# A change to a kernel

A Trainium2 kernel in Tile. Each change is traced through the code before it is run; then its result is given, and at the end why.

## The inputs

From the reference program:

~~~python
D_MODEL = 1024
BATCH = 1
SEQ = 256
DEPTH = 4
DEC_BATCH = 1
DEC_SEQ = 64
PAST_LEN = 256
CHUNK = 64
N_MIXERS = 3
N_RET = (DEPTH + 2) // 3
N_POOL = (DEPTH + 1) // 3
N_ATT = DEPTH // 3
D_FF = 2816
EPS = 1e-6
RET_HEADS = 4
RET_DK = D_MODEL // RET_HEADS
RET_DV = 2 * D_MODEL // RET_HEADS
ROPE_BASE = 10000.0
POOL_WINDOWS = (2, 4, 8, 16)
POOL_GROUPS = 4
POOL_GC = D_MODEL // POOL_GROUPS
POOL_BUF = 15
ATT_HEADS = 16
ATT_HD = D_MODEL // ATT_HEADS
LEFT_CHUNKS = 8
BAND_ROWS = LEFT_CHUNKS * CHUNK
REL_MIN = -(CHUNK - 1)
REL_MAX = 256
REL_SIZE = REL_MAX - REL_MIN + 1
NEG_INF = -1e30
kernel_name = 'hybrid_streaming_encoder_step'
F32 = jnp.float32
_drawn_inputs = setup_inputs
def setup_inputs(seed: int = 0) -> dict:
    key = jax.random.key(seed)
    ks = jax.random.split(key, 26)
    def nrm(k, shape, scale):
        return jax.random.normal(k, shape, F32) * scale
    wc = min(BAND_ROWS, PAST_LEN)
    d = D_MODEL
    return {
        'x_prompt': nrm(ks[0], (BATCH, SEQ, d), 1.0),
        'x_sample': nrm(ks[1], (DEC_BATCH, DEC_SEQ, d), 1.0),
        'c_prompt': nrm(ks[2], (BATCH, d), 1.0),
        'c_sample': nrm(ks[3], (DEC_BATCH, d), 1.0),
        'state_ret': nrm(ks[4], (N_RET, DEC_BATCH, RET_HEADS, RET_DK, RET_DV), 0.5),
        'state_pool': nrm(ks[5], (N_POOL, DEC_BATCH, POOL_BUF, d), 1.0),
        'cache_att_k': nrm(ks[6], (N_ATT, DEC_BATCH, wc, ATT_HEADS, ATT_HD), 1.0),
        'cache_att_v': nrm(ks[7], (N_ATT, DEC_BATCH, wc, ATT_HEADS, ATT_HD), 1.0),
        'norm_g': 1.0 + nrm(ks[8], (DEPTH, 3, d), 0.02),
        'ada_w': nrm(ks[9], (DEPTH, d, 9 * d), 0.5 * d ** -0.5),
        'ada_b': nrm(ks[10], (DEPTH, 9 * d), 0.02),
        'ffn1_w_in': nrm(ks[11], (DEPTH, d, 2 * D_FF), d ** -0.5),
        'ffn1_w_out': nrm(ks[12], (DEPTH, D_FF, d), D_FF ** -0.5),
        'ffn2_w_in': nrm(ks[13], (DEPTH, d, 2 * D_FF), d ** -0.5),
        'ffn2_w_out': nrm(ks[14], (DEPTH, D_FF, d), D_FF ** -0.5),
        'ret_w_in': nrm(ks[15], (N_RET, d, 6 * d), d ** -0.5),
        'ret_w_out': nrm(ks[16], (N_RET, 2 * d, d), (2 * d) ** -0.5),
        'ret_gn_g': 1.0 + nrm(ks[17], (N_RET, RET_HEADS, RET_DV), 0.02),
        'pool_w': nrm(ks[18], (N_POOL, POOL_GROUPS, POOL_GC, POOL_GC), POOL_GC ** -0.5),
        'pool_b': nrm(ks[19], (N_POOL, d), 0.02),
        'pool_scale': 1.0 + nrm(ks[20], (N_POOL, d), 0.02),
        'att_w_qkv': nrm(ks[21], (N_ATT, d, 3 * d), d ** -0.5),
        'att_w_o': nrm(ks[22], (N_ATT, d, d), d ** -0.5),
        'att_q_g': 1.0 + nrm(ks[23], (N_ATT, ATT_HD), 0.02),
        'att_k_g': 1.0 + nrm(ks[24], (N_ATT, ATT_HD), 0.02),
        'att_rel_bias': nrm(ks[25], (N_ATT, ATT_HEADS, REL_SIZE), 0.5),
    }
def setup_inputs(seed=0):
    import zlib
    import numpy as np
    out = dict(_drawn_inputs(seed))
    spreads = {}
    factors = {'cache_att_k': 2.8, 'ret_gn_g': 8.0, 'pool_b': 4.746, 'pool_scale': 8.0, 'att_q_g': 8.0}
    for name, (base, spread) in spreads.items():
        noise = np.random.default_rng([zlib.crc32(name.encode()), seed]).standard_normal(out[name].shape)
        drawn = base * np.exp(spread * noise) if base else spread * noise
        out[name] = __import__('jax').numpy.asarray(drawn.astype(out[name].dtype))
    for name, factor in factors.items():
        out[name] = (out[name] * factor).astype(out[name].dtype)
    return out
~~~

## The kernel

This version passes the check below. Parts that the changes do not touch are left out, as marked.

~~~python
import heapq
from collections import deque
from contextlib import ExitStack
import numpy as np
import concourse.bass as bass
import concourse.tile as tile
from concourse import mybir
from concourse._compat import with_exitstack
F32 = mybir.dt.float32
F32R = mybir.dt.float32r
I32 = mybir.dt.int32
AF = mybir.ActivationFunctionType
ALU = mybir.AluOpType
AX = mybir.AxisListType
PSUM = bass.MemoryType.PSUM
P = 128
D = 1024
KT = D // P
NP_, NS = 256, 64
NT = NP_ + NS
SEQS = ((0, NP_), (NP_, NT))
TOKT = ((0, 128), (128, 256), (256, 320))
FULLT = ((0, 128), (128, 256), (192, 320))
NB = NT + 2
NPOOL = NB + 16
XW, TW = 352, 336
DEPTH = 4
DFF = 2816
FT = DFF // P
EPS = 1e-6
RH, RDK, RDV = 4, 256, 512
WINDOWS = (2, 4, 8, 16)
NBUF = 15
NPAIR = 8
HD = 64
REL_MIN, REL_MAX = -63, 256
NEG = -1e30
GAMMA = [1.0 - 2.0 ** (-5.0 - h) for h in range(RH)]
SUBS = []
for _i in range(DEPTH):
    SUBS += [("ffn1", _i), (("ret", "pool", "att")[_i % 3], _i), ("ffn2", _i)]
PE_STEP = 1
ROOM_IN = {"ffn": 0.70, "poo": 0.0, "att": 0.0}
ROOM_NORM = 0.2
ROOM_OUT = {"ffn": 0.6, "ret": 0.5, "poo": 0.0, "att": 0.3}
ROOM_RET = (1, 0, 0, 0, 0, 0, 0, 0, 0, 1, 2, 0)
AHEAD = 3
NRAW, NTWIN, NWIDE = 6, 24, 2
NSPLIT = AHEAD + 1
NORMED_FROM, NORMED_STEP = 8, 2
STAT_AT, SPREAD_AT = 5, 8
RET_DELAYS = (7, 8, 8, 4, 5, 8, 13, 2, 18, 14, 2, 20)
ATT_DELAYS = (3, 6, 8, 10, 12, 13, 14, 15)
ATT_GAP, V_DELAY = 3, 5
RET_EARLY, ATT_EARLY = (9,), (4,)
ATT_LATE = 5
JOINT = tuple((m, kt, h) for kt in range(6) for m, h in ((0, (0, 1)), (1, (0, 1)), (2, (0,))))
JOINT += tuple((m, kt, h) for m, h in ((0, (0, 1)), (1, (0, 1)), (2, (0,))) for kt in (6, 7))
JOINT += tuple((2, kt, (1,)) for kt in range(KT))
def sub_tiles(kind, layer):
    j = layer // 3
    out = []
    if kind in ("ffn1", "ffn2"):
        wi, wo = kind + "_w_in", kind + "_w_out"
        joint = kind == "ffn2" and layer % 3 == 1
        steps = tuple((m, kt, (0, 1)) for m in range(3 if joint else 0, FT) for kt in range(KT))
        for m, kt, halves in (JOINT if joint else ()) + steps:
            out += [(wi, layer, kt, i * DFF + m * P) for i in halves]
        for m in range(KT):
            for kt in range(FT):
                out.append((wo, layer, kt, m * P))
    elif kind == "ret":
        for h in range(RH):
            for base, n, w in ((0, 2, RDK), (D, 2, RDK), (2 * D, 4, RDV), (4 * D, 4, RDV)):
                for m in range(n):
                    for kt in range(KT):
                        out.append(("ret_w_in", j, kt, base + h * w + m * P))
        out += [("ret_w_out", j, kt, m * P) for m, kt in out_order(4 * RH, RET_EARLY)]
    elif kind == "pool":
        for g in range(4):
            for kt in range(2):
                for m in range(2):
                    out.append(("pool_w", (j, g), kt, m * P))
    else:
        for hp, part in att_columns():
            for base in ((0, D), (2 * D,))[part]:
                for kt in range(KT):
                    out.append(("att_w_qkv", j, kt, base + hp * P))
        out += [("att_w_o", j, kt, m * P) for m, kt in out_order(NPAIR, ATT_EARLY)]
    return out
def out_order(nk, early):
    cuts = (0, *early, nk)
    out = [(m, kt) for a, b in zip(cuts, cuts[1:]) for m in range(4) for kt in range(a, b)]
    return out + [(m, kt) for m in range(4, KT) for kt in range(nk)]
def att_columns():
    out = [(0, 0), (1, 0), (0, 1), (1, 1)]
    for hp in range(2, NPAIR):
        out += [(hp, 0)] if hp >= ATT_LATE else [(hp, 0), (hp, 1)]
    return out + [(hp, 1) for hp in range(ATT_LATE, NPAIR)]
def chunk_starts(subs):
    starts, n = [], 0
    for kind, layer in subs:
        starts.append(n)
        n += len(sub_tiles(kind, layer)) // 8
    return starts, n
def ada_plan(subs):
    starts, total = chunk_starts(subs)
    due, room = {}, [0.0] * total
    for n, (kind, layer) in enumerate(subs):
        w_in = {"ffn1": 44, "ffn2": 44, "ret": 48, "att": 24, "pool": 0}[kind]
        size = len(sub_tiles(kind, layer)) // 8
        due[3 * n + 2] = starts[n] + w_in
        if n + 1 < len(subs):
            due[3 * n + 3] = starts[n] + max(w_in, size - 3)
            due[3 * n + 4] = starts[n] + w_in
        for c in range(size):
            if 3 <= c < size - 2:
                own = ROOM_IN if c < w_in else ROOM_OUT
                room[starts[n] + c] = ROOM_RET[c % 12] if kind == "ret" and c < w_in else own[kind[:3]]
                if kind[:3] == "ffn" and c < 2 * NORMED_FROM:
                    room[starts[n] + c] = ROOM_NORM
    order = sorted(due, key=lambda v: (due[v], v))
    got = np.concatenate([[0.0], np.cumsum(room)])
    plan = {}
    on_pe, done = [], 0
    for v in order:
        if got[due[v] - 2] >= done + KT:
            for t in range(KT):
                done += 1
                c = max(1, int(np.searchsorted(got, done - 1e-6)) - 1)
                plan.setdefault(c, []).append(("d", v, t))
        else:
            on_pe.append(v)
    at = 1.0
    for i, v in enumerate(on_pe):
        rest = min((due[u] - 2 - at) / (KT / PE_STEP * (k + 1)) for k, u in enumerate(on_pe[i:]))
        for kt in range(0, KT, PE_STEP):
            plan.setdefault(int(at), []).append(("a", v, kt))
            at += max(0.0, rest)
    return plan
def ada_layout(subs):
    return {v: what for todo in ada_plan(subs).values() for what, v, _ in todo} | {0: "a", 1: "a"}
class Consts:
    def __init__(self):
        self.at, self.parts, self.n = {}, [], 0
    def add(self, name, a):
        a = np.asarray(a, np.float32).reshape(P, -1)
        self.at[name] = (self.n, self.n + a.shape[1])
        self.parts.append(a)
        self.n += a.shape[1]
def constants():
    c = Consts()
    c.add("ident", np.eye(P))
    blk = np.zeros((P, 2))
    blk[:64, 0] = 1.0
    blk[64:, 1] = 1.0
    c.add("blk", blk)
    c.add("ones", np.ones((P, 1)))
    own = (np.arange(P) >= NP_ - NPOOL + P) & (np.arange(P) < NT - NPOOL + P)
    c.add("own", own)
    c.add("rest", ~own)
    return c
# ... lines 163 to 179 left out
def windows():
    out = np.zeros((P, 4, 448))
    for g, w in enumerate(WINDOWS):
        for i in range(NP_):
            for p in range(max(0, i - w + 1), i + 1):
                r, c = (p, i) if p < P else (p - P, 256 + i - P)
                out[r, g, c] = 1.0 / min(i + 1, w) - (p == i)
        first = P - NPOOL
        for i in range(NS):
            c = 384 + i
            for p in range(i - w + 1, i + 1):
                row = first + NP_ + p if p >= 0 else first + NB + NBUF + p
                out[row, g, c] = 1.0 / w - (p == i)
            out[first + NT + 1, g, c] = min(i + 1, w) / w - 1.0
    return out.astype(np.float32)
CONSTS, TABLES = constants(), tables()
class Stream:
    def __init__(self, k, subs):
        self.k, self.nc = k, k.nc
        self.plan = ada_plan(subs)
        _, self.total = chunk_starts(subs)
        self.units = [("a", 1, kt) for kt in range(KT)]
        self.units += [("a", 0, kt) for kt in range(6)] + [("m", 0)] + [("a", 0, kt) for kt in range(6, 8)]
# ... lines 203 to 215 left out
    def load(self):
        if self.next_load >= len(self.units):
            return
        u = self.units[self.next_load]
        self.next_load += 1
        t = self.k.raw.tile([P, 1024], F32, tag="raw", name="raw")
        src = self.k.wmain[u[1]] if u[0] == "m" else self.k.wada[u[1], u[2]]
        self.nc.sync.dma_start(out=t, in_=src)
        self.loaded.append((u, t))
    def take(self, u):
        got, t = self.loaded.popleft()
        assert got == u, (got, u)
        return t
    def split_hi(self, c):
        if c < self.total:
            t = self.take(("m", c))
            hi = self.k.split.tile([P, 1024], F32R, tag="hi", name="hi")
            self.nc.scalar.activation(out=hi, in_=t, func=AF.Copy)
            self.split_t[c] = [hi, t]
    def split_lo(self, c):
        if c < self.total:
            hi, t = self.split_t[c]
            lo = self.k.split.tile([P, 1024], F32R, tag="lo", name="lo")
            self.nc.vector.tensor_tensor(out=lo, in0=t, in1=hi.bitcast(F32), op=ALU.subtract)
            self.load()
            self.split_t[c][1] = lo
    def next_tile(self):
        return self.next_tiles(1)
# ... lines 244 to 259 left out
        hi, lo = self.split_t[self.chunk]
# ... lines 261 to 263 left out
class Kernel:
    def __init__(self, ctx, tc, a, subs):
        self.tc, self.nc, self.a = tc, tc.nc, a
        self.subs = subs
        self.wmain, self.wada = a["wmain"], a["wada"]
        self.now, self.queued, self.queue = 0, 0, []
        self.rx_at = 0
        self.unfinished = self.hid = None
        one = self.one = ctx.enter_context(tc.tile_pool(name="one", bufs=1))
        self.raw = ctx.enter_context(tc.tile_pool(name="raw", bufs=NRAW))
        self.split = ctx.enter_context(tc.tile_pool(name="split", bufs=NSPLIT))
        self.mod = ctx.enter_context(tc.tile_pool(name="mod", bufs=4))
        self.small = ctx.enter_context(tc.tile_pool(name="small", bufs=2))
        self.twin = ctx.enter_context(tc.tile_pool(name="twin", bufs=NTWIN))
        self.wide = ctx.enter_context(tc.tile_pool(name="wide", bufs=NWIDE))
        self.mm = ctx.enter_context(tc.tile_pool(name="mm", bufs=2, space=PSUM))
        self.wk = ctx.enter_context(tc.tile_pool(name="wk", bufs=3, space=PSUM))
        self.adap = ctx.enter_context(tc.tile_pool(name="adap", bufs=1, space=PSUM))
        def load(name, shape):
            t = one.tile(shape, F32, tag=name, name=name)
            self.nc.sync.dma_start(out=t, in_=a[name])
            return t
        nc = self.nc
        self.ct = load("ct", [P, KT, 2])
        self.stream = Stream(self, subs)
        self.x = load("xt", [P, KT, NT])
        self.norm_g = load("norm_gt", [P, 3 * DEPTH, KT, 1])
        self.ada_b = load("ada_bt", [P, 9 * DEPTH, KT, 1])
        cst = load("cst", [P, CONSTS.n])
        one.tile([P, 8], F32, tag="line", name="line")
        self.ident, self.blk, self.ones = cst[:, 0:P], cst[:, P:P + 2], cst[:, P + 2:P + 3]
        self.own, self.rest = cst[:, P + 3:P + 4], cst[:, P + 4:P + 5]
        def load_late():
            self.cb = load("cb", [P, 2, D])
            self.at(6, lambda: nc.scalar.activation(out=self.cb, in_=self.cb, func=AF.Silu))
            tab = load("tab", [P, TABLES.n])
            self.vecs = load("vecs", [P, 52])
            def const(name, *dims):
                lo, hi = TABLES.at[name]
                ap = tab[:, lo:hi]
                return ap.rearrange("p (a b) -> p a b", b=dims[1]) if dims else ap
            self.cos, self.sin = const("cos"), const("sin")
            self.dec, self.kdec = const("dec", RH, 256), const("kdec", RH, 3)
            self.qdec = const("qdec", RH, NS)
        self.load_late = load_late
        self.junk = one.tile([P, D], F32, tag="junk", name="junk")
        self.xh = one.tile([P, KT, XW], F32R, tag="xh", name="xh")
        self.xl = one.tile([P, KT, XW], F32R, tag="xl", name="xl")
        self.rx = one.tile([P, NPOOL], F32, tag="rx", name="rx")
        self.acc = one.tile([P, 384], F32, tag="acc", name="acc")
        self.cpad = one.tile([P, KT, 32], F32, tag="cpad", name="cpad")
# ... lines 315 to 319 left out
    def mm3(self, out, hi, lo, xh, xl, start, stop):
        t = self.nc.tensor
        t.matmul(out=out, lhsT=hi, rhs=xh, start=start, stop=False)
        t.matmul(out=out, lhsT=hi, rhs=xl, start=False, stop=False)
        t.matmul(out=out, lhsT=lo, rhs=xh, start=False, stop=stop)
    def keep_going(self, n):
        ps = self.wk.tile([P, 512], F32, tag="wk", name="idle")
        for _ in range(n):
            self.nc.tensor.matmul(out=ps[:, 0:NT], lhsT=self.xh[:, 0, 0:P], rhs=self.xl[:, 0, 0:NT], start=True, stop=True)
    def banks(self):
        return self.mm.tile([P, 2, 512], F32, tag="mm", name="mm")
    def pair(self):
        t = self.banks()
        return t[:, 0], t[:, 1], t
    def bank(self):
        return self.banks()[:, 0]
    def four_banks(self):
        t = (self.banks(), self.banks())
        return [t[i % 2][:, i // 2] for i in range(4)]
    def spare_bank(self):
        return self.adap.tile([P, 512], F32, tag="ada", name="spare")
    def twins(self, name, dt=F32, n=2):
        return self.twin.tile([P, n, TW], dt, tag="twin", name=name)
    def single(self, name):
        return self.wide.tile([P, NT], F32, tag="wide", name=name)
    def parts(self, src):
        t = self.twins("part", F32R)
        hi, lo = t[:, 0, 0:NT], t[:, 1, 0:NT]
        self.nc.scalar.activation(out=hi, in_=src, func=AF.Copy)
        self.nc.vector.tensor_tensor(out=lo, in0=src, in1=hi.bitcast(F32), op=ALU.subtract)
        return hi, lo
    def parts_later(self, src, done):
        t = self.twins("part", F32R)
        hi, lo = t[:, 0, 0:NT], t[:, 1, 0:NT]
        self.nc.scalar.activation(out=hi, in_=src, func=AF.Copy)
        def rest():
            self.nc.vector.tensor_tensor(out=lo, in0=src, in1=hi.bitcast(F32), op=ALU.subtract)
            done((hi, lo))
        self.at(1, rest)
    def rsqrt(self, m, n):
        v = self.nc.vector
        y = self.small.tile([P, n], F32, tag=f"y{n}", name="y")
        hm = self.small.tile([P, n], F32, tag=f"hm{n}", name="hm")
        t = self.small.tile([P, n], F32, tag=f"nt{n}", name="nt")
# ... lines 364 to 371 left out
    def at(self, delay, f):
        self.queued += 1
        heapq.heappush(self.queue, (self.now + delay, self.queued, f))
    def after_norm(self, delay, f):
        self.at(max(delay, self.rx_at - self.now), f)
    def tick(self):
        self.now += 1
        while self.queue and self.queue[0][0] <= self.now:
            heapq.heappop(self.queue)[2]()
    def flush(self):
        while self.queue:
            heapq.heappop(self.queue)[2]()
    def ada_pe(self, v, kts):
        nc = self.nc
        for kt in kts:
            if kt == 0:
                self.ada_ps = self.adap.tile([P, 512], F32, tag="ada", name="ada")[:, 0:256]
# ... lines 389 to 393 left out
        if kts[-1] == KT - 1:
            tr = self.small.tile([P, KT, 32], F32, tag="adat", name="adat", bufs=1)
            nc.vector.transpose(out=tr.rearrange("p t s -> p (t s)"), in_=self.ada_ps)
            o = self.mod.tile([P, KT, 2], F32, tag=f"mod{v % 3}", name="mod")
            self.ada_end(v, o, tr[:, :, 0:2])
    def ada_dve(self, v, i):
        nc = self.nc
        if i == 0:
            self.modv[v] = self.mod.tile([P, KT, 2], F32, tag=f"mod{v % 3}", name="mod")
        t = self.stream.take(("d", v, i))
        for s in range(2):
            nc.vector.scalar_tensor_tensor(out=self.junk, in0=t, scalar=1.0, in1=self.cb[:, s], op0=ALU.mult,
                                           op1=ALU.mult, accum_out=self.modv[v][:, i, s:s + 1])
        self.stream.load()
        if i == KT - 1:
            self.ada_end(v, self.modv[v], self.modv[v])
    def ada_end(self, v, o, src):
        tt = self.nc.vector
        n, what = divmod(v, 3)
        dims = [P, KT, 2]
        tt.tensor_tensor(out=o, in0=src, in1=self.ada_b[:, v].to_broadcast(dims), op=ALU.add)
        kind = self.subs[n][0]
        if what == 1:
            tt.scalar_tensor_tensor(out=o, in0=o, scalar=1.0, in1=self.norm_g[:, n].to_broadcast(dims),
                                    op0=ALU.add, op1=ALU.mult)
        elif what == 2 and kind in ("ffn1", "ffn2"):
            tt.tensor_scalar(out=o, in0=o, scalar1=0.5, scalar2=None, op0=ALU.mult)
        self.modv[v] = o
    def operand_hi(self, n, t):
        g = self.modv[3 * n + 1]
        for s, (b, e) in enumerate(SEQS):
            self.nc.scalar.activation(out=self.xh[:, t, b:e], in_=self.x[:, t, b:e], func=AF.Copy,
                                      scale=g[:, t, s:s + 1])
    def operand_lo(self, n, t):
        g = self.modv[3 * n + 1]
        for s, (b, e) in enumerate(SEQS):
            self.nc.vector.scalar_tensor_tensor(
                out=self.xl[:, t, b:e], in0=self.x[:, t, b:e], scalar=g[:, t, s:s + 1],
                in1=self.xh[:, t, b:e].bitcast(F32), op0=ALU.mult, op1=ALU.subtract)
    def square(self, t):
        sq = self.acc if t == 0 else self.single("sq")
        self.nc.scalar.activation(out=sq[:, 0:NT], in_=self.x[:, t, :], func=AF.Square)
        return sq
    def add_square(self, t, sq):
        if t:
            self.nc.vector.tensor_tensor(out=self.acc[:, 0:NT], in0=self.acc[:, 0:NT], in1=sq[:, 0:NT], op=ALU.add)
    def shift_columns(self, n):
        nc = self.nc
        b = self.modv[3 * n]
        nc.scalar.activation(out=self.xh[:, :, NT:NB], in_=b, func=AF.Copy)
        nc.vector.tensor_tensor(out=self.xl[:, :, NT:NB], in0=b, in1=self.xh[:, :, NT:NB].bitcast(F32), op=ALU.subtract)
    def rstd(self, cols):
        ps = self.wk.tile([P, 512], F32, tag="wk", name="stat")
        for k, (b, e) in enumerate(cols):
            self.nc.tensor.matmul(out=ps[:, k:k + 1], lhsT=self.acc[:, b:e], rhs=self.ones, start=True, stop=True)
        m = self.small.tile([P, 3], F32, tag="m3", name="m3")
        self.nc.vector.tensor_scalar(out=m, in0=ps[:, 0:3], scalar1=1.0 / D, scalar2=EPS, op0=ALU.mult, op1=ALU.add)
        return self.rsqrt(m, 3)
    def begin(self, stat_at=STAT_AT, spread_at=SPREAD_AT):
        nc = self.nc
        st = {}
        def stat():
            st["y"] = self.rstd(tuple((P * k, P * k + P) for k in range(3)))
        def spread():
            y = st["y"]
            ps = self.wk.tile([P, 512], F32, tag="wk", name="rps")
            for k, (b, e) in enumerate(TOKT):
                nc.tensor.matmul(out=ps[:, b:e], lhsT=y[:, k:k + 1].to_broadcast([P, P]), rhs=self.ident[:, 0:e - b],
                                 start=True, stop=True)
            nc.vector.tensor_copy(out=self.rx[:, 0:NT], in_=ps[:, 0:NT])
        self.at(stat_at, stat)
        self.at(spread_at, spread)
        self.rx_at = self.now + spread_at
    def residual(self, n, m, ps, gain=None):
        nc = self.nc
        pooled = gain is not None
        if not pooled:
            self.finish_operand()
        g = self.modv[3 * n + 2] if gain is None else gain
        for s, (b, e) in enumerate(SEQS):
            nc.vector.scalar_tensor_tensor(out=self.x[:, m, b:e], in0=ps[:, b:e], scalar=g[:, m, s:s + 1],
                                           in1=self.x[:, m, b:e], op0=ALU.mult, op1=ALU.add)
        if pooled:
            self.finish_operand()
        self.after_residual(n, m)
    def after_residual(self, n, m):
        if n + 1 == len(self.subs):
            self.nc.scalar.dma_start(out=self.a["yt"][:, m], in_=self.x[:, m])
            return
        self.operand_hi(n + 1, m)
        sq = self.square(m)
        def rest():
            self.operand_lo(n + 1, m)
            self.add_square(m, sq)
        self.unfinished = rest
        if m == KT - 1:
            self.finish_operand()
        else:
            self.at(1, self.finish_operand)
    def finish_operand(self):
        f, self.unfinished = self.unfinished, None
        if f is not None:
            f()
    def project(self, ps, ncol=NB):
        for kt in range(KT):
            hi, lo = self.stream.next_tile()
            self.mm3(ps[:, 0:ncol], hi, lo, self.xh[:, kt, 0:ncol], self.xl[:, kt, 0:ncol], kt == 0, kt == KT - 1)
    def normed(self, ps):
        n = ps.shape[1]
        t = self.twins("twin", n=n)
        self.nc.vector.tensor_tensor(out=t[:, :, 0:NB], in0=ps[:, :, 0:NB],
                                     in1=self.rx[:, None, 0:NB].to_broadcast([P, n, NB]), op=ALU.mult)
        return [t[:, i] for i in range(n)]
    def shifted(self, t, func=AF.Identity):
        for s, (b, e) in enumerate(SEQS):
            self.nc.scalar.activation(out=t[:, b:e], in_=t[:, b:e], func=func, bias=t[:, NT + s:NT + s + 1])
        return t
    def normed_operand(self, n, nh, nl):
        nc = self.nc
        g, b = self.modv[3 * n + 1], self.modv[3 * n]
        def high(kt):
            u = self.single("normed")
            nc.vector.tensor_tensor(out=u, in0=self.x[:, kt], in1=self.rx[:, 0:NT], op=ALU.mult)
            for s, (c0, c1) in enumerate(SEQS):
                nc.scalar.activation(out=u[:, c0:c1], in_=u[:, c0:c1], func=AF.Identity, scale=g[:, kt, s:s + 1],
                                     bias=b[:, kt, s:s + 1])
            nc.scalar.activation(out=nh[:, kt], in_=u, func=AF.Copy)
            self.at(1, lambda: nc.vector.tensor_tensor(out=nl[:, kt], in0=u, in1=nh[:, kt].bitcast(F32),
                                                       op=ALU.subtract))
        for kt in range(KT):
            self.after_norm(self.rx_at - self.now + 3 + NORMED_STEP * kt, lambda kt=kt: high(kt))
    def ffn_evac(self, ps, hid, normed=False):
        nc = self.nc
        def combine(g, u, out):
            nc.vector.tensor_tensor(out=out, in0=u, in1=g, op=ALU.mult)
            self.parts_later(out, hid.append)
        if normed:
            t = self.twins("twin")
            g, u = t[:, 0, 0:NT], t[:, 1, 0:NT]
            nc.scalar.activation(out=g, in_=ps[0][:, 0:NT], func=AF.Silu)
            self.at(1, lambda: combine(g, ps[1][:, 0:NT], u))
            return
        if ps[2] is not None:
            g, u = self.normed(ps[2])
        else:
            t = self.twins("twin")
            g, u = t[:, 0], t[:, 1]
            for z, b in zip((g, u), ps):
                nc.vector.tensor_tensor(out=z[:, 0:NB], in0=b[:, 0:NB], in1=self.rx[:, 0:NB], op=ALU.mult)
        self.shifted(g, AF.Silu)
        self.shifted(u)
        self.at(2, lambda: combine(g[:, 0:NT], u[:, 0:NT], u[:, 0:NT]))
    def ffn_step(self, ps, kt, halves=(0, 1), operand=None):
        xh, xl = (t[:, kt] for t in operand or (self.xh[:, :, 0:NB], self.xl[:, :, 0:NB]))
        for i in halves:
            hi, lo = self.stream.next_tile()
            self.mm3(ps[i][:, 0:xh.shape[1]], hi, lo, xh, xl, kt == 0, kt == KT - 1)
    def ffn_joint(self, before):
        hid = self.hid = []
        self.begin(9, 11)
        ps = [self.pair(), self.pair(), [self.spare_bank(), None, None]]
        for m, kt, halves in JOINT:
            if m == 0:
                for f in before.get(kt, ()):
                    f()
            if halves == (1,) and kt == 0:
                ps[m][1] = self.wk.tile([P, 512], F32, tag="wk", name="half")
            self.ffn_step(ps[m], kt, halves)
            if kt == KT - 1 and 1 in halves:
                self.after_norm(1, lambda m=m: self.ffn_evac(ps[m], hid))
    def ffn(self, n):
        with self.tc.tile_pool(name=f"ffn{n}", bufs=1) as fp:
            self.ffn_in(fp, n)
            self.ffn_out(n)
    def ffn_in(self, fp, n):
        hid, first = self.hid, 3
        if hid is None:
            hid = self.hid = []
            first = 0
            self.begin()
        operand = [fp.tile([P, KT, NT], F32R, tag=name, name=name) for name in ("nh", "nl")]
        self.normed_operand(n, *operand)
        for m in range(first, FT):
            ps = self.pair()
            normed = m >= NORMED_FROM
            for kt in range(KT):
                self.ffn_step(ps, kt, operand=operand if normed else None)
            self.after_norm(1, lambda ps=ps, normed=normed: self.ffn_evac(ps, hid, normed))
    def ffn_out(self, n):
        hid, self.hid = self.hid, None
        pool_next = n + 1 < len(self.subs) and self.subs[n + 1][0] == "pool"
        for m in range(KT):
            po = self.bank()
            for kt in range(FT):
                hi, lo = self.stream.next_tile()
                if m == KT - 1 and kt == 0:
                    if n + 1 < len(self.subs):
                        self.shift_columns(n + 1)
                if pool_next and m == 3 and kt == 0:
                    self.old_rows()
                if kt >= len(hid):
                    self.flush()
                h, l = hid[kt]
                self.mm3(po[:, 0:NT], hi, lo, h, l, kt == 0, kt == FT - 1)
            self.residual(n, m, po)
    def retention(self, n, layer):
        nc, a, j = self.nc, self.a, layer // 3
        with self.tc.tile_pool(name=f"ret{n}", bufs=2) as rp:
            y1 = [None] * (4 * RH)
            self.begin()
            for h in range(RH):
                self.retention_head(rp, j, h, y1)
            self.out_projection(n, 4 * RH, RET_EARLY, y1)
    def retention_head(self, rp, j, h, y1):
        nc, a = self.nc, self.a
        q, k, v, g, o, on = [], [], [], [], [], []
        vt = rp.tile([P, 3, RDV], F32, tag="vt", name="vt", bufs=1)
        kd = rp.tile([P, 3, RDK], F32, tag="kd", name="kd", bufs=1)
        sd = rp.tile([P, 448 + 2 * NS], F32, tag="sd", name="sd", bufs=1)
        mv = self.small.tile([P, 3, 2], F32, tag="mv", name="mv")
        def wk():
            return self.wk.tile([P, 512], F32, tag="wk", name="wk")
        def linear(ps, dst):
            dst += [self.shifted(t) for t in self.normed(ps)]
        def gated(ps):
            g.extend(self.shifted(t, AF.Silu) for t in self.normed(ps))
        def rotate(z):
            z0, z1 = (t[:, 0:NT] for t in z)
            r = self.twins("rot")
            r0, r1 = r[:, 0, 0:NT], r[:, 1, 0:NT]
            v_ = nc.vector.tensor_tensor
            v_(out=r0, in0=z0, in1=self.cos, op=ALU.mult)
            v_(out=r1, in0=z1, in1=self.sin, op=ALU.mult)
            v_(out=r0, in0=r0, in1=r1, op=ALU.subtract)
            v_(out=z0, in0=z0, in1=self.sin, op=ALU.mult)
            v_(out=z1, in0=z1, in1=self.cos, op=ALU.mult)
            v_(out=r1, in0=z0, in1=z1, op=ALU.add)
            z[:] = [r0, r1]
        def halves(t):
            return ((0, P, 0),) if t < 2 else ((NS, P, NS), (NS, P, 0))
        def k_rows(ts):
            ps = wk()
            for i, t in enumerate(ts):
                b, e = FULLT[t]
                for d in range(2):
                    nc.tensor.transpose(out=ps[:, 256 * i + P * d:256 * i + P * d + P], in_=k[d][:, b:e],
                                        identity=self.ident)
            for i, t in enumerate(ts):
                for b, e, o in halves(t):
                    nc.scalar.activation(out=kd[o:o + e - b, t, :], in_=ps[b:e, 256 * i:256 * i + 256], func=AF.Copy,
                                         scale=self.kdec[b:e, h, t:t + 1])
        def v_rows(t):
            b, e = FULLT[t]
            ps = wk()
            for i in range(4):
                nc.tensor.transpose(out=ps[:, P * i:P * i + P], in_=v[i][:, b:e], identity=self.ident)
            for b, e, o in halves(t):
                nc.scalar.activation(out=vt[o:o + e - b, t, :], in_=ps[b:e, :], func=AF.Copy)
        def scores():
            ps = wk()
# ... lines 654 to 665 left out
        def attend(t):
            ps = wk()
            pairs = (((sd[:, 0:128], vt[:, 0]),), ((sd[:, 128:256], vt[:, 0]), (sd[:, 256:384], vt[:, 1])),
                     ((sd[:, 384:512], s0[:, 0]), (sd[:, 448:576], s0[:, 1]), (sd[:, 320:448], vt[:, 2])))[t]
            for i, (w, x) in enumerate(pairs):
                nc.tensor.matmul(out=ps, lhsT=w, rhs=x, start=i == 0, stop=i == len(pairs) - 1)
            o.append(ps)
            st = self.small.tile([P, 6], F32, tag="bn", name="bn")
            nc.vector.bn_stats(out=st, in_=ps)
            nc.vector.bn_aggr(out=mv[:, t, :], in_=st)
        def group_norm():
            m = self.small.tile([P, 3], F32, tag="gnm", name="gnm")
            nc.vector.tensor_scalar(out=m, in0=mv[:, :, 1], scalar1=EPS, scalar2=None, op0=ALU.add)
            y = self.rsqrt(m, 3)
            nb = self.small.tile([P, 3], F32, tag="gnb", name="gnb")
            nc.vector.scalar_tensor_tensor(out=nb, in0=mv[:, :, 0], scalar=-1.0, in1=y, op0=ALU.mult, op1=ALU.mult)
            for t in range(3):
                u = rp.tile([P, RDV], F32, tag="on", name="on", bufs=3)
                nc.scalar.activation(out=u, in_=o[t], func=AF.Identity, scale=y[:, t:t + 1], bias=nb[:, t:t + 1])
                on.append(u)
        def gate(i):
            ps = wk()
            for t in (2, 0, 1):
                b, e = FULLT[t]
                nc.tensor.transpose(out=ps[:, b:e], in_=on[t][:, P * i:P * i + P], identity=self.ident)
            c = 16 * j + 4 * h + i
            y = self.single("y")
            nc.vector.scalar_tensor_tensor(out=y, in0=ps[:, 0:NT], scalar=self.vecs[:, c:c + 1], in1=g[i][:, 0:NT],
                                           op0=ALU.mult, op1=ALU.mult)
            y1[4 * h + i] = self.parts(y)
        def state_prompt(d):
            ps = wk()
            for t in range(2):
                nc.tensor.matmul(out=ps, lhsT=kd[:, t, P * d:P * d + P], rhs=vt[:, t], start=t == 0, stop=t == 1)
            st = rp.tile([P, RDV], F32, tag="st", name="st", bufs=2)
            nc.scalar.activation(out=st, in_=ps, func=AF.Copy)
            nc.gpsimd.dma_start(out=a["ret_p"][j, h, d], in_=st)
        def state_sample():
            ps = [wk(), wk()]
            for d in range(2):
                r = slice(NS * d, NS * d + NS)
                nc.tensor.matmul(out=ps[d], lhsT=kd[r, 2, P * d:P * d + P], rhs=vt[r, 2], start=True, stop=True)
            def store(d):
                st = rp.tile([P, RDV], F32, tag="st", name="st", bufs=2)
                nc.vector.scalar_tensor_tensor(out=st, in0=s0[:, d], scalar=float(GAMMA[h] ** 64), in1=ps[d],
                                               op0=ALU.mult, op1=ALU.add)
                nc.gpsimd.dma_start(out=a["ret_s"][j, h, d], in_=st)
            store(0)
            self.at(1, lambda: store(1))
        def columns(f):
            ps = self.banks()
            for i in range(2):
                self.project(ps[:, i])
            self.after_norm(1, lambda: f(ps))
        s0 = None
        def load_state():
            nonlocal s0
            s0 = rp.tile([P, 2, RDV], F32, tag="s0", name="s0", bufs=1)
            (nc.gpsimd if h else nc.sync).dma_start(out=s0, in_=a["s0"][j, h])
        self.at(12, load_state)
        for z in (q, k):
            columns(lambda ps, z=z: linear(ps, z))
            self.after_norm(1, lambda z=z: rotate(z))
        self.at(RET_DELAYS[0], lambda: k_rows((0, 1)))
        self.at(RET_DELAYS[1], scores)
        self.at(RET_DELAYS[2], lambda: k_rows((2,)))
        for _ in range(2):
            columns(lambda ps: linear(ps, v))
        for t in range(3):
            self.at(RET_DELAYS[3] + t, lambda t=t: v_rows(t))
            self.at(RET_DELAYS[4] + t, lambda t=t: attend(t))
        self.at(RET_DELAYS[5], group_norm)
        last = h == RH - 1
        for i in range(4):
            self.at(RET_DELAYS[6] + (1 if last else RET_DELAYS[7]) * i, lambda i=i: gate(i))
        for d in range(2):
            self.at(RET_DELAYS[8] + d if last else RET_DELAYS[9] + RET_DELAYS[10] * d, lambda d=d: state_prompt(d))
        self.at(RET_DELAYS[11], state_sample)
        for _ in range(2):
            columns(gated)
    def out_projection(self, n, nk, early, operands):
        ps = dict(enumerate(self.four_banks()))
        for i, (m, kt) in enumerate(out_order(nk, early)):
            hi, lo = self.stream.next_tile()
            if m == KT - 1 and kt == 0 and n + 1 < len(self.subs):
                self.shift_columns(n + 1)
            if operands[kt] is None:
                self.flush()
            if kt == 0 and m >= 4:
                ps[m] = self.spare_bank() if m == 4 else self.bank()
            h, l = operands[kt]
            self.mm3(ps[m][:, 0:NT], hi, lo, h, l, kt == 0, kt == nk - 1)
            if kt == nk - 1:
                self.residual(n, m, ps[m])
    def old_rows(self):
        nc = self.nc
        buf = self.single("buf")[:, 0:KT * 16].rearrange("p (a b) -> p a b", b=16)
        nc.gpsimd.dma_start(out=buf, in_=self.a["buf"])
        def split():
            nc.scalar.activation(out=self.xh[:, :, NB:NPOOL], in_=buf, func=AF.Copy)
            nc.vector.tensor_tensor(out=self.xl[:, :, NB:NPOOL], in0=buf,
                                    in1=self.xh[:, :, NB:NPOOL].bitcast(F32), op=ALU.subtract)
        self.at(3, split)
    def pooling(self, n, layer):
        nc, a = self.nc, self.a
        v = nc.vector
        cols = ((0, P), (P, 2 * P), (NPOOL - P, NPOOL))
        with self.tc.tile_pool(name=f"pool{n}", bufs=1) as pp:
            def one(name, shape):
                return pp.tile(shape, F32, tag=name, name=name)
            g, b = self.modv[3 * n + 1], self.modv[3 * n]
            win = one("win", [P, 4, 448])
            nc.gpsimd.dma_start(out=win, in_=a["win"])
            gain, add = one("gain", [P, KT, 2]), one("add", [P, KT, 2])
            rows = one("rows", [P, KT, 2, NBUF])
            for s, (_, e) in enumerate(SEQS):
                v.tensor_tensor(out=gain[:, :, s], in0=self.modv[3 * n + 2][:, :, s], in1=self.vecs[:, 40:48],
                                op=ALU.mult)
                v.tensor_tensor(out=add[:, :, s], in0=gain[:, :, s], in1=self.vecs[:, 32:40], op=ALU.mult)
                nc.scalar.activation(out=rows[:, :, s], in_=self.x[:, :, e - NBUF:e], func=AF.Copy)
            u = [one(f"u{t}", [P, D]) for t in range(3)]
            four = self.four_banks()
            ps = {(0, 0): four[0], (1, 0): four[2], (0, 1): four[1], (1, 1): four[3]}
            for q in range(2):
                ps[2, q] = self.wk.tile([P, 512], F32, tag="wk", name="pm")
# ... lines 791 to 805 left out
            for t in range(3):
                nc.scalar.activation(out=u[t][:, 0:512], in_=ps[t, 0], func=AF.Copy, scale=y[:, t:t + 1])
            for t in range(3):
                v.tensor_scalar(out=u[t][:, 512:D], in0=ps[t, 1], scalar1=y[:, t:t + 1], scalar2=None, op0=ALU.mult)
            if n + 1 < len(self.subs):
                self.shift_columns(n + 1)
            def mix(m):
                po = self.wk.tile([P, 512], F32, tag="wk", name="pw")
                for t, (w0, w1, b0, b1) in enumerate(((0, 256, 0, 256), (256, 384, 128, 256), (384, 448, 256, 320))):
                    nc.tensor.matmul(out=po[:, b0:b1], lhsT=u[t][:, P * m:P * m + P], rhs=win[:, m // 2, w0:w1],
                                     start=t != 1, stop=t != 0)
                self.residual(n, m, po, gain)
            cuts = (0, 3, 5, 7, KT)
            self.ffn_joint({kt: [lambda m=m: mix(m) for m in range(b, e)]
                            for kt, (b, e) in enumerate(zip(cuts, cuts[1:]))})
            rp = self.wk.tile([P, 512], F32, tag="wk", name="rps")
            for t, (c0, c1) in enumerate(TOKT):
# ... lines 823 to 832 left out
    def attention(self, n, layer):
        nc, a = self.nc, self.a
        with self.tc.tile_pool(name=f"att{n}", bufs=2) as ap:
            o1 = [None] * NPAIR
            self.chain = 0
            self.begin()
            pairs = [self.attention_pair(ap, hp, o1) for hp in range(NPAIR)]
            for hp, part in att_columns():
                pairs[hp][part]()
            self.out_projection(n, NPAIR, ATT_EARLY, o1)
    def attention_pair(self, ap, hp, o1):
# ... lines 844 to 847 left out
        def start():
            nonlocal fb, fs, ck, cv, vt, pr, pt
            fb = ap.tile([P, 2, 384], F32, tag="fb", name="fb")
            nc.gpsimd.dma_start(out=fb, in_=a["fb"][:, hp])
            nc.gpsimd.memset(fb[0:64, :, 320:384], NEG)
            fs = ap.tile([P, 384], F32, tag="fs", name="fs")
# ... lines 854 to 856 left out
            ck = ap.tile([P, NP_], F32, tag="ck", name="ck")
            nc.gpsimd.dma_start(out=ck, in_=a["ckt"][:, hp])
            vt = ap.tile([P, 3, P], F32, tag="vt", name="vt")
            pr = ap.tile([P, 1152], F32, tag="pr", name="pr")
            pt = [pr[:, 384 * e:384 * e + 384] for e in range(3)]
        def old_values():
            nonlocal cv
            cv = ap.tile([P, 2, P], F32, tag="cv", name="cv")
            nc.gpsimd.dma_start(out=cv, in_=a["cv"][:, :, P * hp:P * hp + P])
        def wk():
            return self.wk.tile([P, 512], F32, tag="wk", name="wk")
        def linear(ps, names):
            sq = self.twins("sq") if names == "qk" else None
            for i, (t, name) in enumerate(zip(self.normed(ps), names)):
                z[name] = self.shifted(t)[:, 0:NT]
                if name == "v":
                    nc.gpsimd.dma_start(out=a["v_o"][hp], in_=z[name])
                else:
                    z[name + "2"] = sq[:, i]
                    nc.scalar.activation(out=z[name + "2"][:, 0:NT], in_=z[name], func=AF.Square)
        def stats():
            ps = wk()
            for t, (b, e) in enumerate(TOKT):
                for i, s in enumerate(("q2", "k2")):
                    c = 6 * i + 2 * t
                    for o in ((0,) if e - b == P else (0, 64)):
                        nc.tensor.matmul(out=ps[o:o + e - b, c:c + 2], lhsT=z[s][:, b:e], rhs=self.blk,
                                         start=True, stop=True)
            m = self.small.tile([P, 12], F32, tag="m12", name="m12")
            ts(out=m, in0=ps[:, 0:12], scalar1=1.0 / HD, scalar2=EPS, op0=ALU.mult, op1=ALU.add)
            y = z["y"] = self.rsqrt(m, 12)
            rq = z["rq"] = self.small.tile([P, 6], F32, tag="rq", name="rq")
            ts(out=rq, in0=y[:, 0:6], scalar1=HD ** -0.5, scalar2=None, op0=ALU.mult)
        def v_rows():
            ps = wk()
            for t, (b, e) in enumerate(FULLT):
                nc.tensor.transpose(out=ps[:, P * t:P * t + P], in_=z["v"][:, b:e], identity=self.ident)
            nc.scalar.activation(out=vt.rearrange("p a b -> p (a b)"), in_=ps[:, 0:384], func=AF.Copy)
            meet()
        def keys():
# ... lines 897 to 910 left out
        def softmax(parts):
            n = len(parts)
            nm = self.small.tile([P, n], F32, tag=f"nm{n}", name="nm")
            sm = self.small.tile([P, n], F32, tag=f"sm{n}", name="sm")
            for i, p in enumerate(parts):
                nc.vector.tensor_reduce(out=nm[:, i:i + 1], in_=p, axis=AX.X, op=ALU.max, negate=True)
                nc.scalar.activation(out=p, in_=p, func=AF.Exp, bias=nm[:, i:i + 1], accum_out=sm[:, i:i + 1])
            def divide():
                nc.vector.reciprocal(out=sm, in_=sm)
                for i, p in enumerate(parts):
                    ts(out=p, in0=p, scalar1=sm[:, i:i + 1], scalar2=None, op0=ALU.mult)
            self.at(1, divide)
        def scored(out, ps, rq, bias):
            nc.vector.scalar_tensor_tensor(out=out, in0=ps, scalar=rq, in1=bias, op0=ALU.mult, op1=ALU.add)
# ... lines 925 to 938 left out
        def sample_scores():
            ps = wk()
            q, k = z["q"], z["kq"]
            for b, f, old in ((0, 256, ck), (256, 384, k[:, 192:320])):
                for e in range(2):
                    r = slice(64 * e, 64 * e + 64)
                    nc.tensor.matmul(out=ps[r, b:f], lhsT=q[r, 256:320], rhs=old[r], start=True, stop=True)
            p = pr[:, 768:1152]
            for e in range(2):
                r = slice(64 * e, 64 * e + 64)
                scored(p[r], ps[r, 0:384], z["rq"][r, 4 + e:5 + e], fs[r])
            softmax([p])
        def turn(e):
            ps = wk()
            for i in range(3):
                c = 384 * e + P * i
                nc.tensor.transpose(out=ps[:, P * i:P * i + P], in_=pr[:, c:c + P], identity=self.ident)
            nc.scalar.activation(out=pt[e], in_=ps[:, 0:384], func=AF.Copy)
        def values():
            ps = wk()
            steps = []
            for e in range(2):
                r = slice(64 * e, 64 * e + 64)
                s = pt[2].rearrange("p (t x) -> p t x", t=3)[:, :, r]
                steps.append((((0, 128), vt[:, 0, r], pt[e][:, 0:128], True, True),
# ... lines 964 to 967 left out
                              ((256, 320), vt[:, 2, r], s[:, 2], False, True)))
            for pair in zip(*steps):
                for e, ((b, f), w, x, first, final) in enumerate(pair):
                    nc.tensor.matmul(out=ps[64 * e:64 * e + 64, b:f], lhsT=w, rhs=x, start=first, stop=final)
            o1[hp] = self.parts(ps[:, 0:NT])
        def meet():
            z["met"] = z.get("met", 0) + 1
            if z["met"] == 2:
                self.at(1, values)
        def columns(names):
            ps = self.banks()[:, 0:len(names)]
            for i in range(len(names)):
                self.project(ps[:, i])
            self.after_norm(1, lambda: linear(ps, names))
        def first():
            start()
            columns("qk")
            self.chain = max(self.now, self.rx_at - 1, self.chain + ATT_GAP)
            turns = [lambda e=e: turn(e) for e in range(3)]
            steps = (stats, keys, prompt_scores, sample_scores, *turns, meet)
            self.at(self.chain - self.now + 6, old_values)
            for delay, f in zip(ATT_DELAYS, steps):
                self.at(self.chain - self.now + delay, f)
        def second():
            columns("v")
            self.at(V_DELAY, v_rows)
        return first, second
def build(ctx, tc, a, subs=SUBS):
    k = Kernel(ctx, tc, a, subs)
    nc = k.nc
# ... lines 998 to 1017 left out
    for n, (kind, layer) in enumerate(subs):
        if kind in ("ffn1", "ffn2"):
# ... lines 1020 to 1026 left out
@with_exitstack
def kernel_body(ctx, tc, a, subs=SUBS):
    with tc.manual_schedule():
        build(ctx, tc, a, subs)
def feature_major(v, n):
    return np.ascontiguousarray(np.asarray(v).reshape(n, KT, P).transpose(2, 0, 1))
def lay_out(inputs, subs=SUBS):
    i = {k: np.asarray(v) for k, v in inputs.items()}
    f = np.float32
    tiles = [t for kind, layer in subs for t in sub_tiles(kind, layer)]
    wmain = np.empty((len(tiles) // 8, P, 8, P), f)
    for n, (w, j, kt, col) in enumerate(tiles):
# ... lines 1039 to 1056 left out
    vecs = np.concatenate([
# ... lines 1058 to 1060 left out
        np.tile(qg, 2)[:, None], np.tile(kg, 2)[:, None], np.tile(qg, 2)[:, None], np.tile(kg, 2)[:, None],
# ... lines 1062 to 1080 left out
OUTS = {
# ... lines 1082 to 1088 left out
def kernel(**inputs):
# ... lines 1090 to 1093 left out
    for name, v in lay_out(inputs).items():
        v = np.ascontiguousarray(v, dtype=np.float32)
        arrays[f"in_{name}"] = v
        a[name] = nc.dram_tensor(f"in_{name}", v.shape, F32, kind="ExternalInput").ap()
    for name, shape in OUTS.items():
        a[name] = nc.dram_tensor(f"out_{name}", shape, F32, kind="ExternalOutput").ap()
# ... lines 1100 to 1113 left out
~~~

## The check

Each version is built for the chip and then run in the instruction-level simulator with its race detector on. The run must end, and the outputs must be finite and agree with the reference within bounds. A version can fail by a data race, a semaphore race, a deadlock, NaN or inf, wrong values, a read of memory that it has not written, or a refusal by the build. The simulator fills memory that was never written with NaN and refuses most reads of bytes that still belong to an earlier tile. Tile gives a tile its slot at its first write; tiles of one tag take their slots in the order in which the code first writes them, while other ready work may be reordered; a deadlock over slots is found when the kernel is built. The race detector takes semaphore waits and drains, with what follows from them, as order. Queue order serves between TensorE's matmuls and transposes, except in the row-tile case below; on another engine it does not order a compute instruction's write after an earlier compute instruction's read, whatever the distance. It also counts as data races, when nothing orders them, two engines on one PSUM bank and 32-partition quadrant, reads included; two matmuls from different row tiles of one tiling mode into one bank and quadrant; and two Pool instructions in which different Q7 cores both read or both write the same 16 partitions, the cores being counted from each operand's start partition. A wait on an engine's compute instruction covers its earlier compute instructions. Most reads of SBUF or PSUM bytes last written under another tensor's name are refused, padding included.

## Change 1, to the kernel above

~~~diff
--- before.py
+++ after.py
@@ -42,7 +42,7 @@
 PE_STEP = 1
 ROOM_IN = {"ffn": 0.70, "poo": 0.0, "att": 0.0}
 ROOM_NORM = 0.2
-ROOM_OUT = {"ffn": 0.6, "ret": 0.5, "poo": 0.0, "att": 0.3}
+ROOM_OUT = {"ffn": 0.6, "ret": 0.5, "poo": 0.0, "att": 0.0}
 ROOM_RET = (1, 0, 0, 0, 0, 0, 0, 0, 0, 1, 2, 0)
 AHEAD = 3
 NRAW, NTWIN, NWIDE = 6, 24, 2
@@ -52,6 +52,7 @@
 RET_DELAYS = (7, 8, 8, 4, 5, 8, 13, 2, 18, 14, 2, 20)
 ATT_DELAYS = (3, 6, 8, 10, 12, 13, 14, 15)
 ATT_GAP, V_DELAY = 3, 5
+SHIFT_AT = 5
 RET_EARLY, ATT_EARLY = (9,), (4,)
 ATT_LATE = 5
 JOINT = tuple((m, kt, h) for kt in range(6) for m, h in ((0, (0, 1)), (1, (0, 1)), (2, (0,))))
@@ -90,8 +91,8 @@
     return out
 def out_order(nk, early):
     cuts = (0, *early, nk)
-    out = [(m, kt) for a, b in zip(cuts, cuts[1:]) for m in range(4) for kt in range(a, b)]
-    return out + [(m, kt) for m in range(4, KT) for kt in range(nk)]
+    out = [(m, kt) for a, b in zip(cuts, cuts[1:]) for m in range(5) for kt in range(a, b)]
+    return out + [(m, kt) for m in range(5, KT) for kt in range(nk)]
 def att_columns():
     out = [(0, 0), (1, 0), (0, 1), (1, 1)]
     for hp in range(2, NPAIR):
@@ -111,14 +112,16 @@
         size = len(sub_tiles(kind, layer)) // 8
         due[3 * n + 2] = starts[n] + w_in
         if n + 1 < len(subs):
-            due[3 * n + 3] = starts[n] + max(w_in, size - 3)
+            ahead = 3 if kind in ("ffn1", "ffn2") else (size - w_in) * (KT - SHIFT_AT) // KT
+            due[3 * n + 3] = starts[n] + max(w_in, size - ahead)
             due[3 * n + 4] = starts[n] + w_in
         for c in range(size):
             if 3 <= c < size - 2:
                 own = ROOM_IN if c < w_in else ROOM_OUT
                 room[starts[n] + c] = ROOM_RET[c % 12] if kind == "ret" and c < w_in else own[kind[:3]]
                 if kind[:3] == "ffn" and c < 2 * NORMED_FROM:
-                    room[starts[n] + c] = ROOM_NORM
+                    joint = n and subs[n - 1][0] == "pool"
+                    room[starts[n] + c] = 0.0 if c < 6 or joint else ROOM_NORM
     order = sorted(due, key=lambda v: (due[v], v))
     got = np.concatenate([[0.0], np.cumsum(room)])
     plan = {}
@@ -295,7 +298,7 @@
         self.own, self.rest = cst[:, P + 3:P + 4], cst[:, P + 4:P + 5]
         def load_late():
             self.cb = load("cb", [P, 2, D])
-            self.at(6, lambda: nc.scalar.activation(out=self.cb, in_=self.cb, func=AF.Silu))
+            self.at(10, lambda: nc.scalar.activation(out=self.cb, in_=self.cb, func=AF.Silu))
             tab = load("tab", [P, TABLES.n])
             self.vecs = load("vecs", [P, 52])
             def const(name, *dims):
@@ -466,15 +469,11 @@
         self.rx_at = self.now + spread_at
     def residual(self, n, m, ps, gain=None):
         nc = self.nc
-        pooled = gain is not None
-        if not pooled:
-            self.finish_operand()
         g = self.modv[3 * n + 2] if gain is None else gain
         for s, (b, e) in enumerate(SEQS):
             nc.vector.scalar_tensor_tensor(out=self.x[:, m, b:e], in0=ps[:, b:e], scalar=g[:, m, s:s + 1],
                                            in1=self.x[:, m, b:e], op0=ALU.mult, op1=ALU.add)
-        if pooled:
-            self.finish_operand()
+        self.finish_operand()
         self.after_residual(n, m)
     def after_residual(self, n, m):
         if n + 1 == len(self.subs):
@@ -518,8 +517,8 @@
                 nc.scalar.activation(out=u[:, c0:c1], in_=u[:, c0:c1], func=AF.Identity, scale=g[:, kt, s:s + 1],
                                      bias=b[:, kt, s:s + 1])
             nc.scalar.activation(out=nh[:, kt], in_=u, func=AF.Copy)
-            self.at(1, lambda: nc.vector.tensor_tensor(out=nl[:, kt], in0=u, in1=nh[:, kt].bitcast(F32),
-                                                       op=ALU.subtract))
+            self.at(NORMED_STEP, lambda: nc.vector.tensor_tensor(out=nl[:, kt], in0=u, in1=nh[:, kt].bitcast(F32),
+                                                                 op=ALU.subtract))
         for kt in range(KT):
             self.after_norm(self.rx_at - self.now + 3 + NORMED_STEP * kt, lambda kt=kt: high(kt))
     def ffn_evac(self, ps, hid, normed=False):
@@ -744,15 +743,15 @@
         for _ in range(2):
             columns(gated)
     def out_projection(self, n, nk, early, operands):
-        ps = dict(enumerate(self.four_banks()))
+        ps = dict(enumerate((*self.four_banks(), self.spare_bank())))
         for i, (m, kt) in enumerate(out_order(nk, early)):
             hi, lo = self.stream.next_tile()
-            if m == KT - 1 and kt == 0 and n + 1 < len(self.subs):
+            if m == SHIFT_AT and kt == 0 and n + 1 < len(self.subs):
                 self.shift_columns(n + 1)
             if operands[kt] is None:
                 self.flush()
-            if kt == 0 and m >= 4:
-                ps[m] = self.spare_bank() if m == 4 else self.bank()
+            if kt == 0 and m >= 5:
+                ps[m] = self.bank()
             h, l = operands[kt]
             self.mm3(ps[m][:, 0:NT], hi, lo, h, l, kt == 0, kt == nk - 1)
             if kt == nk - 1:
~~~

### Trace

1. The diff, hunk by hunk.
 - ROOM_OUT["att"] goes 0.3 to 0.0, which feeds `ada_plan`.
 - SHIFT_AT = 5 is a new constant.
 - `out_order`: the first group of columns grows from 4 to 5.
 - `ada_plan`: the due of 3n+3 changes for ret, att and pool. The ffn room is 0 for c < 6, and for c < 16 after pool.
 - The Silu of `cb` is delayed 10 instead of 6.
 - `residual`: `finish_operand` always follows the two x updates.
 - `normed_operand`: the nl write comes NORMED_STEP = 2 later instead of 1.
 - `out_projection`: the spare bank (pool `adap`, tag "ada", bufs=1) serves m = 4 from the first group, and `shift_columns` is issued at m = 5.

2. `out_order` against `sub_tiles`: both use the same function, so the weight order and the compute order agree. For ret (nk 16, early 9) the pairs are m 0..4 with kt 0..8, then m 0..4 with kt 9..15, then m 5..7: 45 + 35 + 48 = 128 tiles. For att, 20 + 20 + 24 = 64. The sizes stay 64 and 32 chunks.

3. Main banks in `out_projection`: m 0 and 2 share one "mm" tile, m 1 and 3 the other. m = 5 takes `self.bank()` after residual(0) to residual(3) have been issued, since all of m 0..4 end in the second group. So every reader of the older tile precedes m = 5. The PSUM total is 4 + 3 + 1 = 8 banks, unchanged. Closed.

4. `shift_columns` at m = 5: it writes xh and xl columns NT:NB, while the projection reads only `operands`. It needs modv[3n+3]. In ret, m = 5 starts at tile 80, so chunk 48 + 10 = 58, and the new due is 64 - 16*3//8 = 58. In att it is 24 + 5 = 29, and the due is 32 - 3 = 29. They match.

5. `residual`: x[:, m] is updated, the previous column's `rest` runs, then `after_residual` sets the new one. `rest` touches column m - 1 only, so at most two "wide" tiles are live (NWIDE = 2). Closed.

6. nl delay: high(kt) runs at tick T, high(kt+1) at T + 2. nl(kt) is due at T + 2 too, but was queued later, so it pops second. u(kt) and u(kt+1) then fill the two wide slots. high(kt+2) at T + 4 follows nl(kt) in the code, so its slot comes free. How many ticks a chunk has lies in `next_tiles`, which is left out, so the margin before the first normed column and the margin of the later Silu of `cb` stay unmeasured.

7. The plan must be recomputed, because `adap` has one slot. Sizes are ffn 66, ret 64, pool 2, att 32. Starts are 0, 66, 130, 196, 262, 264, 330, 396, 428, 494, 560, 624.
 Room per ffn: c 6..15 gives 2.0, c 16..43 gives 19.6, c 44..63 gives 12.0, total 33.6. The ffn after pool has 31.6. Ret: c 3..47 gives 3 + 4 + 4 + 4 = 15, c 48..61 gives 7, total 22. Pool and att have 0.
 Cumulative room at the starts: 33.6 at 66, 55.6 at 130, 89.2 at 196, 122.8 at 262, 122.8 at 264, 154.4 at 330, 188.0 at 396, 188.0 at 428.

8. The greedy test `got[due[v] - 2] >= done + KT`, in due order.
 - v2 and v4 (due 44): got[42] = 20.2 against 8 and 16. v3 (63): 31.8 against 24.
 - v5 and v7 (114): 46.6 against 32 and 40. v6 (124): 52.6 against 48.
 - v8 and v10: 75.8 against 56 and 64. v9: 87.4 against 72. v11 and v13: 109.4 against 80 and 88. v12: 121.0 against 96.
 - v14 and v16: 122.8 against 104 and 112. v15 (264): 122.8 against 120.
 - v17 and v19: 141.0 against 128 and 136. v18: 152.6 against 144.
 - v20 and v22: 174.6 against 152 and 160. v21: 186.2 against 168.
 - v23 and v25 (420): 188.0 against 176 and 184.
 - v24 (425): got[423] = 188.0 against 192. This fails, so v24 joins `on_pe`.
 - The later ones pass: v26 and v28 have 208.2 against 192 and 200; v33 has 274.2 against 256; v35 has 297.4 against 264.

9. Does the old code also put v24 on TensorE? Its ffn had 13 * 0.2 = 2.6 before c 16, so 34.2 each. Five of them plus 22 make 193.0 at chunk 396, and att c 24..26 adds 0.9. 193.9 >= 192 holds, so v24 went to VectorE and no planned vector used `ada_pe`; only v0 and v1 did, at the start. The change therefore creates a new kind of use.

10. Placement of v24: `rest = (425 - 2 - 1) / 8 = 52.75`, and `at` starts at 1.0. The eight units fall at chunks 1, 53, 106, 159, 212, 264, 317 and 370. In `ada_pe`, kt == 0 makes `self.ada_ps = self.adap.tile(... tag="ada" ...)`; the reader, `nc.vector.transpose(... in_=self.ada_ps)`, is issued only when `kts[-1] == KT - 1`, at chunk 370. The accumulating lines between are left out. The printed allocation at kt 0 and the single transpose after kt 7 show one tile serving all eight units.

11. Who else takes tag "ada" in chunks 1 to 370? The retention of n = 1 does: its out projection starts at chunk 66 + 48 = 114 and calls `self.spare_bank()`. That tile's first write is the mm3 of (m = 4, kt = 0), tile 36 of the order, in chunk 118. By then v24 has written its tile at chunks 1, 53 and 106, and its units at 159 and later are still ahead.

12. Could the slot be freed in time? `adap` has bufs=1, and the release of `ada_ps` depends on all its accessors, the transpose at chunk 370 among them. That transpose needs the matmuls of kt 3..7. They stand behind the spare bank's matmul on TensorE, and the Trainium skill's TensorE page has matmuls starting and completing in program order. The matmul at chunk 118 waits for the transpose, which waits for matmuls behind it. The body also runs under `tc.manual_schedule()`, so nothing printed moves those units ahead. `ffn_joint` at chunk 264 would meet the same cycle.

13. Weighing: steps 2 to 5 close and step 6 leaves tick margins open. The cycle of step 12 holds on every schedule and is met while slots are assigned, before any value could be compared. The forecast is a deadlock over the single "ada" slot, found by the build.

Verdict before the run: it deadlocks (chance of passing: 4 in 100).

### Result

The version deadlocked.

~~~text
DeadlockException: Deadlock detected!
Tile spare_5113 (needed by I-5313, InstMatmult from kernel.py::325) is waiting for a slot of tag 'ada' of pool 'adap' (bufs=1); all of that tag's slots are held by ada_369.
Tile hi_5325 (needed by I-5326, InstActivation from kernel.py::236) is waiting for a slot of tag 'hi' (without tag= or offset=, a tile's tag is its name) of pool 'split' (bufs=4); all of that tag's slots are held by hi_5155, hi_5185, hi_5237, hi_5285.
Tile raw_5347 (needed by I-5348, InstDMACopy from kernel.py::226) is waiting for a slot of tag 'raw' (without tag= or offset=, a tile's tag is its name) of pool 'raw' (bufs=6); all of that tag's slots are held by raw_5171, raw_5210, raw_5223, raw_5262, raw_5301, raw_5311.
If the tiles on a line above must be live at the same time, raise bufs= for their tag or give some of them another tag.
  line 1099, in kernel: with tile.TileContext(nc) as tc:
~~~

## Trying a fix

Step 12 of the trace found this cycle: `ada_369` is v24's tile, held since chunk 1, and `spare_5113` is the retention's m = 4 bank. Step 8 gives its origin, 188.0 against 192; the repair supplies the missing 4.0. The hi and raw lines are likely its backlog.

~~~diff
--- before.py
+++ after.py
@@ -41,5 +41,5 @@
     SUBS += [("ffn1", _i), (("ret", "pool", "att")[_i % 3], _i), ("ffn2", _i)]
 PE_STEP = 1
-ROOM_IN = {"ffn": 0.70, "poo": 0.0, "att": 0.0}
+ROOM_IN = {"ffn": 0.73, "poo": 0.0, "att": 0.0}
 ROOM_NORM = 0.2
 ROOM_OUT = {"ffn": 0.6, "ret": 0.5, "poo": 0.0, "att": 0.0}
~~~

Each ffn gains 28 * 0.03 = 0.84, five gain 4.2, so got[423] is 192.2 and v24 goes to VectorE. Later tests hold too: v28 has 213.18 against 208, v27 224.84 against 216, v35 about 304 against 272. `on_pe` is empty, as before the change. The lead exceeds the old plan's by under one unit at chunk 264, so the mod slots should serve. The unmeasured ticks of `normed_operand` are the main risk. Chance of passing: 84 in 100.

The patched version passed the check.

The pass confirms that v24 on VectorE removes the deadlock and that the delays step 6 left open hold in the simulator; the patched version was not run on a chip. The patch cures the fault for the check and for this plan, with a margin of 0.2 at v24, and takes back no line of the change. The fallback to `on_pe` remains: another place to mend is `ada_plan`, which could keep such units clear of `spare_bank()` and its tile.

## Why change 1 failed

The rule, from the code and the message, is that a one-slot tag cannot be taken while the tile that holds it still has accessors to come, and that this deadlocks when those accessors depend on the new tile's first write or stand behind it in an engine's fixed order, as v24's later matmuls do on TensorE. Before the change `out_projection` already called `spare_bank()` at m = 4; what protected it was the plan's room, which left no planned tile on that tag.

On a chip. The build stops while the instructions are being ordered, so no program exists and nothing reaches a chip.

The trace in hindsight. The trace's forecast was right. Steps 8 to 12 decided it, and they recount correctly.

Step 1 is false where it says that "the due of 3n+3 changes for ret, att and pool". For att it is 425 before and after; for the ret of n = 1 it goes from 127 to 124, and for pool from 262 to 264.

Step 6 left tick margins open because `next_tiles` is left out. The patched version keeps those delays and passes, which settles them for the simulator only. Step 10 inferred the single tile across partly hidden `ada_pe` lines, and the message bears it out. The second collision, in `ffn_joint` at chunk 264, was not run; the patched version lacks it, as nothing is on `on_pe`.

To carry over. When a change alters the budgets of a planner with a fallback path, recompute the plan with real numbers, and check whether any item newly falls back onto a one-slot tag that other code takes while the item's tile is still in use.
